# A change to a kernel

A Trainium2 kernel in Tile. Each change is traced through the code before it is run; then its result is given, and at the end why.

## The inputs

From the reference program:

~~~python
D_MODEL = 1024
BATCH = 1
SEQ = 512
DEPTH = 2
N_MIXERS = 4
MIX_WIDTH = D_MODEL
GROUP_WIDTH = MIX_WIDTH // N_MIXERS
S5_WIDTH = GROUP_WIDTH
S5_GROUP_CH = 16
S5_GROUPS = S5_WIDTH // S5_GROUP_CH
S5_STATE = 64
CONV_WIDTH = GROUP_WIDTH
CONV_K = 31
MLA_HEADS = 4
MLA_V_DIM = GROUP_WIDTH // MLA_HEADS
MLA_NOPE_DIM = MLA_V_DIM
MLA_ROPE_DIM = MLA_NOPE_DIM // 2
MLA_Q_RANK = GROUP_WIDTH
MLA_KV_RANK = GROUP_WIDTH // 2
GQA_HEADS = 4
GQA_KV_HEADS = 2
GQA_HEAD_DIM = GROUP_WIDTH // GQA_HEADS
D_FF = ((8 * D_MODEL // 3 + 127) // 128) * 128
FFN_CONV_K = 3
GRID_W = 64
Q_BLOCK = 128
ROPE_THETA = 10000.0
NORM_EPS = 1e-6
IN_SIZES = (S5_WIDTH, 2 * CONV_WIDTH, MLA_Q_RANK, MLA_KV_RANK, MLA_ROPE_DIM,
            GQA_HEADS * GQA_HEAD_DIM, GQA_KV_HEADS * GQA_HEAD_DIM, GQA_KV_HEADS * GQA_HEAD_DIM)
IN_COLS = sum(IN_SIZES)
IN_SPLIT_POINTS = tuple(int(v) for v in np.cumsum(IN_SIZES)[:-1])
kernel_name = 'hymba_style_s5_conformer_mla_gqa_encoder'
~~~

The reference program's inputs, by name, type and shape:

~~~text
x: float32 [1, 512, 1024]
attn_norm_g: float32 [2, 1024]
w_in: float32 [2, 1024, 1696]
s5_lam_re: float32 [2, 2, 16, 64]
s5_lam_im: float32 [2, 2, 16, 64]
s5_log_step: float32 [2, 2, 16]
s5_b_re: float32 [2, 2, 16, 64, 16]
s5_b_im: float32 [2, 2, 16, 64, 16]
s5_c_re: float32 [2, 2, 16, 16, 64]
s5_c_im: float32 [2, 2, 16, 16, 64]
s5_d: float32 [2, 256]
s5_w_glu: float32 [2, 256, 256]
s5_b_glu: float32 [2, 256]
conv_dw_w: float32 [2, 31, 256]
conv_dw_b: float32 [2, 256]
conv_ln_g: float32 [2, 256]
conv_ln_b: float32 [2, 256]
mla_q_norm_g: float32 [2, 256]
mla_w_uq: float32 [2, 256, 384]
mla_kv_norm_g: float32 [2, 128]
mla_w_ukv: float32 [2, 128, 512]
gqa_q_norm_g: float32 [2, 64]
gqa_k_norm_g: float32 [2, 64]
mix_norm_g: float32 [2, 4, 256]
w_out: float32 [2, 1024, 1024]
ffn_norm_g: float32 [2, 1024]
ffn_w_up: float32 [2, 1024, 5632]
ffn_conv_w: float32 [2, 3, 5632]
ffn_conv_b: float32 [2, 5632]
ffn_w_down: float32 [2, 2816, 1024]
final_norm_g: float32 [1024]
~~~

## The kernel

This version passes the check below. Parts that the changes do not touch are left out, as marked.

~~~python
import math
from contextlib import ExitStack
import concourse.bass as bass
import concourse.tile as tile
from concourse import mybir
from concourse._compat import with_exitstack
F32 = mybir.dt.float32
F32R = mybir.dt.float32r
I32 = mybir.dt.int32
AF = mybir.ActivationFunctionType
ALU = mybir.AluOpType
AX = mybir.AxisListType
PSUM = bass.MemoryType.PSUM
DRAM = bass.MemoryType.DRAM
P = 128
D = 1024
S = 512
L = 2
KT = D // P
DFF = 2816
NPAIR = DFF // P
PARTS = (6, 6, 6, 4)
OUTP = ((3,), (0, 1, 2))
CAPS = (3, 4, 4)
ORDER = ("SGMCpsgmyc", "SGMCsgmyc")
FAST = False
KEEPP = False
XPE = False
PE_TAPS = (0, 0)
EXPO = 'V'
NATIVE = ()
EARLY = (1, 0)
POST = False
CONV_PE = ((False, False), (False, False))
NOISE = 0.0
SEED = 0
EPS = 1e-6
G = 16
NS = 8
NC_ = S // NS
CK = 31
VEC = {}
_off = 0
for _n, _w in (
    ("attn_g", 8), ("ffn_g", 8), ("s5_d", 2), ("glu_b", 2), ("dw_w", 2 * CK), ("dw_t", 64), ("dw_b", 2),
    ("ln_g", 2), ("ln_b", 2), ("qn_g", 2), ("kvn_g", 1), ("gq_g", 1), ("gk_g", 1),
    ("mix_g", 8), ("fc_w", 3 * 2 * NPAIR), ("fc_b", 2 * NPAIR),
):
    VEC[_n] = (_off, _w)
    _off += _w
VECW = _off
CST = {}
_off = 0
for _n, _w in (
    ("ident", P), ("ones", P), ("blk", P), ("perm_g", P), ("perm_m", P),
    ("cos_g", S), ("sin_g", S), ("cos_m", S), ("sin_m", S), ("cmask", 64),
):
    CST[_n] = (_off, _w)
    _off += _w
CSTW = _off
NSLOT = 51
NBIG = 18
SLOTW = S + 3
XW = S + 32
S5W = 3 * G + 4 * G * 16
def _window(ap, dims, offset):
    return bass.AP(tensor=ap.tensor, offset=ap.offset + offset, ap=dims)
class _Ap:
    def __init__(self, base, chain, proto):
        self.base, self.chain, self.proto = base, chain, proto
    @property
    def shape(self):
        return self.proto.shape
    def _do(self, name, *a, **k):
        return _Ap(self.base, self.chain + ((name, a, k),), getattr(self.proto, name)(*a, **k))
    def __getitem__(self, i):
        return self._do("__getitem__", i)
    def rearrange(self, *a, **k):
        return self._do("rearrange", *a, **k)
    def bitcast(self, d):
        return self._do("bitcast", d)
    def window(self, dims, offset):
        return _Ap(self.base, self.chain + (("window", (dims, offset), {}),), _window(self.proto, dims, offset))
    def unsqueeze(self, d):
        return self._do("unsqueeze", d)
    def to_broadcast(self, s):
        return self._do("to_broadcast", s)
    def real(self):
        r = self.base.ap
        for name, a, k in self.chain:
            r = _window(r, *a) if name == "window" else getattr(r, name)(*a, **k)
        return r
class _Buf:
    def __init__(self, space, shape, dtype, words, ap=None):
        self.space, self.shape, self.dtype, self.words, self.ap = space, shape, dtype, words, ap
        self.writer, self.readers, self.users, self.at, self.cap = None, [], 0, None, None
class _Op:
    __slots__ = ("idx", "alts", "outs", "ins", "deps", "succ", "ndep", "ready", "rank", "bias", "eng", "done", "t0", "bufs")
def _free(ap):
    n = 1
    for d in ap.shape[1:]:
        n *= d
    return n
class _Plan:
    SETS = {"Exp": "exp", "Ln": "ln", "Tanh": "exp", "Sigmoid": "sig", "Silu": "silu", "Gelu_apprx_tanh": "gelu",
            "Sin": "silu"}
    def __init__(self, tc, pool, slots, banks, proto):
        self.tc, self.nc, self.pool = tc, tc.nc, pool
        self.slots, self.banks, self.proto = slots, banks, proto
        self.ops = []
        self.V, self.A, self.T, self.X, self.G = (_Eng(self, e) for e in ("V", "A", "T", "X", "G"))
        self.bias = 0
        self.made = 0
    def buf(self, space, shape, dtype, cap=None):
        words = 1
        for d in shape[1:]:
            words *= d
        if space != "ps":
            space = "t" if words <= 64 else "s" if words <= SLOTW else "b"
        b = _Buf(space, list(shape), dtype, words)
        b.cap = cap
        base = self.banks[0] if space == "ps" else self.proto
        return _Ap(b, (), self._view(base[:, :].bitcast(dtype), b))
    def _view(self, base, b):
        ap = base[0:b.shape[0], 0:b.words]
        if len(b.shape) > 2:
            names = "abcdef"[:len(b.shape) - 1]
            ap = ap.rearrange(f"p ({' '.join(names)}) -> p {' '.join(names)}",
                              **{c: s for c, s in zip(names, b.shape[1:])})
        return ap
    def _make(self, b):
        if b.space == "ps":
            b.ap = self._view(self.banks[b.at[1]], b)
            return
        cls, j = b.at
        self.made += 1
        t = self.pool.tile([128, b.words], b.dtype, tag=f"{cls}{j}", name=f"v{self.made}_{cls}{j}")
        b.ap = self._view(t, b)
    def fixed(self, ap):
        b = _Buf("fixed", list(ap.shape), None, 0, ap)
        return _Ap(b, (), ap)
    def add(self, alts):
# ... lines 143 to 145 left out
        for fn, a, k in alts[0][2] if alts[0][1] == "group" else [alts[0][1:4]]:
            op.outs += [z.base for z in (a[0], k.get("accum_out")) if isinstance(z, _Ap)]
            op.ins += [z.base for z in list(a[1:]) + list(k.values()) if isinstance(z, _Ap)]
            if fn == "matmul" and not k.get("start", True):
                op.ins.append(a[0].base)
        op.outs, op.ins = list(dict.fromkeys(op.outs)), list(dict.fromkeys(op.ins))
        deps = set()
        for b in op.ins:
            if b.writer is not None:
                deps.add(b.writer)
        for b in op.outs:
            if b.writer is not None:
                deps.add(b.writer)
            deps.update(b.readers)
# ... lines 160 to 164 left out
        op.deps = deps
        op.bias = self.bias
        for b in dict.fromkeys(op.ins + op.outs):
            b.users += 1
        self.ops.append(op)
        return op
    def tiled(self, mms):
        d = max(_cost("T", *m)[4] for m in mms) + 53.0 * (len(mms) - 1)
        return self.add([("T", "group", mms, {}, d, 0.0, 0.0)])
    def after(self, op, ap):
        op.deps.add(ap.base.writer)
    def run(self):
        ops = self.ops
        for op in ops:
            op.succ = []
            op.bufs = [b for b in dict.fromkeys(op.outs + op.ins) if b.space != "fixed"]
        for op in ops:
            for d in sorted(op.deps, key=lambda z: z.idx):
                d.succ.append(op)
        for op in reversed(ops):
            c = min(al[4] + al[5] for al in op.alts)
            m = c
            for s in op.succ:
                if op.alts[0][0] == "T" and s.alts[0][0] == "T" and s.outs[0] is op.outs[0]:
                    m = max(m, s.rank)
                else:
                    m = max(m, s.rank + c + 200.0)
            op.rank = m
        prio = [op.rank - self.BETA * op.idx + op.bias for op in ops]
        self.limit = dict(self.slots, ps=len(self.banks))
        ref, home = list(range(len(ops))), self.settle()
        best, self.spans = None, []
        for i in range(self.PASSES):
            got = self.forward(prio, ref, home, self.spans[-1] if i else None)
            self.spans.append(got[0])
            if best is None or got[0] < best[0]:
                best = got
            prio = self.backward(got[2], got[3])
            ref, home = got[1], {b: at[0] for b, at in got[5]}
        self.span, self.order = best[0], [ops[i] for i in best[1]]
        for op in ops:
            op.done, op.t0, op.eng = best[2][op.idx], best[4][op.idx], best[3][op.idx]
        for b, at in best[5]:
            b.at = at
    def settle(self):
# ... lines 210 to 213 left out
        for op in self.ops:
            for b in op.bufs:
                if b not in home:
                    home[b] = "b" if b.space == "s" and not left["s"] else b.space
                    left[home[b]] -= 1
                    if left[home[b]] < 0:
                        raise RuntimeError("the buffers do not fit: " + home[b])
            for b in op.bufs:
                users[b] -= 1
                if not users[b]:
                    left[home[b]] += 1
        return home
    def backward(self, fin, eng):
# ... lines 227 to 235 left out
        for op in ops:
            if not left[op.idx]:
                heapq.heappush(events, (eng[op.idx][5], 1, op.idx))
        n = 0
        while n < len(ops):
            for e in free:
                if free[e] > now + 1e-6 or not wait[e]:
                    continue
                _, i = heapq.heappop(wait[e])
# ... lines 245 to 253 left out
                for d in ops[i].deps:
# ... lines 255 to 257 left out
                    left[j] -= 1
                    if not left[j]:
                        heapq.heappush(events, (ready[j] + eng[j][5], 1, j))
            if n == len(ops):
                break
            if not any(free[e] <= now + 1e-6 and wait[e] for e in free):
                now = max(now, events[0][0])
            while events and events[0][0] <= now + 1e-6:
                _, k, i = heapq.heappop(events)
                if k:
                    heapq.heappush(wait[eng[i][0]], (-fin[i], i))
        return tail
    def forward(self, prio, ref, home, horizon):
# ... lines 271 to 279 left out
        users, where, kind, first, last = {}, {}, dict(home), {}, {}
# ... lines 281 to 313 left out
        def room(c, k, a, z):
            return z <= a or int(load[c][a:z].max()) + k <= limit[c]
# ... lines 316 to 346 left out
        def put(op):
            flex = len(op.alts) > 1
            for al in op.alts:
                bisect.insort(cand["F" if flex and al[0] == "V" else al[0]], (-prio[op.idx], op.idx, op, al))
# ... lines 351 to 353 left out
        while len(order) < n:
            progress = False
            for e in free:
# ... lines 357 to 359 left out
                for l in (("V", "F") if e == "V" else (e,)):
                    tries = 0
                    for z in cand[l]:
                        k = -z[0]
                        if bk is not None and k <= bk:
                            break
                        if e == "A":
                            st = self.act_of(z[3])
                            if st is not None and st != act_set:
                                k -= self.SWITCH
                                if bk is not None and k <= bk:
                                    continue
                        if tries > self.TRIES and z[2] is not ops[ref[head]]:
                            continue
                        got = fits(z[2])
                        if got is not None:
                            best, bk, bg = z, k, got
                        else:
                            tries += 1
                    if best is not None:
                        break
                if best is None:
                    continue
                progress = True
                op, al = best[2:]
                for z in op.alts:
                    l = cand["F" if len(op.alts) > 1 and z[0] == "V" else z[0]]
                    del l[bisect.bisect_left(l, (best[0], best[1]))]
                for b, c in bg:
                    if c != kind[b]:
                        load[kind[b]][first[b]:last[b] + 1] -= 1
                        load[c][first[b]:last[b] + 1] += 1
                        kind[b] = c
                    where[b] = (c, space[c].pop(0))
                    load[c][head:first[b]] += 1
                    if b.cap:
                        load[b.cap[0]][head:first[b]] += 1
                        held[b.cap[0]] = held.get(b.cap[0], 0) + 1
                started[pos[op.idx]] = True
                while head < n and started[head]:
                    head += 1
                for b in op.bufs:
                    u = users[b]
                    while u and started[u[-1]]:
                        u.pop()
                    z = u[-1] if u else head - 1
                    if z < last[b]:
                        load[kind[b]][max(0, z + 1):last[b] + 1] -= 1
                        if b.cap:
                            load[b.cap[0]][max(0, z + 1):last[b] + 1] -= 1
                        last[b] = z
                dur = al[4]
                if e == "A":
                    st = self.act_of(al)
                    if st is not None and st != act_set:
                        dur += 1300.0
                        act_set = st
# ... lines 417 to 425 left out
            if progress:
                hold[0] = self.HOLD
                continue
            if not events:
                hold[0] = 1e9
                continue
            now = max(now, events[0][0])
            while events and events[0][0] <= now + 1e-6:
                _, k, _, op = heapq.heappop(events)
                if k == 2:
# ... lines 436 to 451 left out
    PASSES = 10
    LAT = {("A", "V"): 140.0, ("V", "V"): 127.0, ("T", "V"): 196.0, ("T", "A"): 197.0, ("V", "A"): 200.0,
           ("A", "T"): 260.0, ("V", "T"): 256.0, ("A", "A"): 110.0, ("T", "T"): 12.0}
    WINDOW = 400
    NEAR = {"s": 4, "b": 1, "t": 1, "ps": 1}
    KEEP = {"s": 10, "b": 3, "t": 4, "ps": 2}
    SWITCH = 3000.0
    BETA = 50.0
    TRIES = 5
    HOLD = 60000.0
    def act_of(self, al):
        f = al[3].get("func") if "func" in al[3] else (al[2][2] if al[1] == "activation" else None)
        return None if f is None else self.SETS.get(str(f).split(".")[-1])
    def emit(self):
        eng = {"V": self.nc.vector, "A": self.nc.scalar, "T": self.nc.tensor, "X": self.nc.sync, "G": self.nc.gpsimd}
        def res(z):
            return z.real() if isinstance(z, _Ap) else z
        with self.tc.manual_schedule():
            for op in self.order:
                for b in op.outs:
                    if b.ap is None:
                        self._make(b)
                e, fn, a, k = op.eng[:4]
                for fn, a, k in a if fn == "group" else [(fn, a, k)]:
                    self.issued(op, getattr(eng[e], fn)(*[res(z) for z in a], **{n: res(z) for n, z in k.items()}))
    def issued(self, op, inst):
        pass
class _Eng:
    def __init__(self, plan, e):
        self._p, self._e = plan, e
    def __getattr__(self, fn):
        def call(*a, **k):
            return self._p.add([_cost(self._e, fn, a, k)])
        return call
def _psum(z):
    return isinstance(z, _Ap) and z.base.space == "ps"
def _cost(e, fn, a, k):
    n = _free(a[0])
# ... lines 490 to 513 left out
    elif e == "A":
        d = (65.0 if _psum(a[1]) else 95.0) + 0.82 * n
        if isinstance(k.get("bias"), _Ap):
            d += 90.0
        if isinstance(k.get("scale"), _Ap):
            d += 90.0
        if "accum_out" in k:
# ... lines 521 to 523 left out
    else:
        d = 470.0 if a[0].shape[0] == P and a[1].shape[0] == P else 640.0
        dma = max(90.0, a[0].shape[0] * n * 4 / 359.0)
    return (e, fn, a, k, d, (2000.0 + dma) if dma else 0.0, dma)
@with_exitstack
def trunk_kernel(
# ... lines 530 to 537 left out
    w_up: bass.AP,
    w_dn: bass.AP,
    vec: bass.AP,
    s5p: bass.AP,
    fin_g: bass.AP,
    cst: bass.AP,
    outT: bass.AP,
):
    nc = tc.nc
    const = ctx.enter_context(tc.tile_pool(name="const", bufs=1))
    psp = ctx.enter_context(tc.tile_pool(name="psp", bufs=1, space=PSUM))
    drp = ctx.enter_context(tc.tile_pool(name="drp", bufs=1, space=DRAM))
    uid = [0]
    def nm(s):
        uid[0] += 1
        return f"{s}{uid[0]}"
    c_sb = const.tile([P, CSTW], F32, name="c_sb")
    eps = const.tile([P, 1], F32, name="eps")
    xs_ = const.tile([P, KT, S], F32, name="xs_")
    fing_ = const.tile([P, KT], F32, name="fing_")
    vec_ = const.tile([P, L, VECW], F32, name="vec_")
    sums_ = const.tile([P, 2, P], F32R, name="sums_")
    slots = ctx.enter_context(tc.tile_pool(name="slots", bufs=1))
    banks = [psp.tile([P, S], F32, name=f"bank{i}") for i in range(8)]
    plan = _Plan(tc, slots, {"s": NSLOT, "b": NBIG, "t": 16}, banks, c_sb)
    V, A, T, X, GP = plan.V, plan.A, plan.T, plan.X, plan.G
    def sb(dtype=F32, shape=(P, S), cap=None):
        return plan.buf("sb", shape, dtype, cap)
    s2 = sb
    def b4(dtype=F32, shape=(P, 1024)):
        return sb(dtype, shape)
    def tiny(shape=(P, 1), dtype=F32):
        return sb(dtype, shape)
    def ps(shape=(P, S)):
        return plan.buf("ps", shape, F32)
    c_sb = plan.fixed(c_sb[:, :])
    X.dma_start(c_sb[:, 0:640], cst[:, 0:640])
    def cs(n):
        o, w = CST[n]
        return c_sb[:, o:o + w]
    ident, ones, blk, perm_g, perm_m = (cs(n) for n in ("ident", "ones", "blk", "perm_g", "perm_m"))
    cos_g, sin_g, cos_m, sin_m, cmask = (cs(n) for n in ("cos_g", "sin_g", "cos_m", "sin_m", "cmask"))
    ones_r, blk_r = plan.fixed(sums_[:, 0, :]), plan.fixed(sums_[:, 1, :])
    eps = plan.fixed(eps[:, :])
    V.memset(eps, EPS)
    V.tensor_copy(ones_r, ones)
    V.tensor_copy(blk_r, blk)
    x = [plan.fixed(xs_[:, k, :]) for k in range(KT)]
    for k in range(KT):
        X.dma_start(x[k], xT[k * P:(k + 1) * P, :])
    fing = plan.fixed(fing_[:, :])
    X.dma_start(fing, fin_g)
    vecs = {}
    def vcol(l, n, j=0):
        o, _ = VEC[n]
        return vecs[l][:, o + j:o + j + 1]
    def load_vec(l):
        vecs[l] = plan.fixed(vec_[:, l, :])
        X.dma_start(vecs[l], vec[l])
    def wget(src, n, cap=True):
        raw = sb(F32, (P, n), ("raw", CAPS[0]) if cap else None)
        hi = sb(F32R, (P, n), ("whi", CAPS[1]) if cap else None)
        lo = sb(F32R, (P, n), ("wlo", CAPS[2]) if cap else None)
        X.dma_start(raw, src)
        copy(hi, raw)
        V.tensor_sub(lo, raw, hi.bitcast(F32))
        return hi, lo
    def mm3(out, w, kts, xh, xl, stride, width, first=True, last=True):
        wh, wl = w
        n = len(kts)
        for i, k in enumerate(kts):
            sl = slice(i * stride, i * stride + width)
            T.matmul(out, wh[:, sl], xh[k], start=(first and i == 0), stop=False)
            T.matmul(out, wh[:, sl], xl[k], start=False, stop=False)
            T.matmul(out, wl[:, sl], xh[k], start=False, stop=(last and i == n - 1))
    def split2(src):
        t_ = b4(F32R, (P, 2, S))
        copy(t_[:, 0], src)
        V.tensor_sub(t_[:, 1], src, t_[:, 0].bitcast(F32))
        return t_
    def split(src):
        hi, lo = s2(F32R), s2(F32R)
        copy(hi, src)
        V.tensor_sub(lo, src, hi.bitcast(F32))
        return hi, lo
    def split_g(src, g):
        hi, lo = s2(F32R), s2(F32R)
        A.activation(hi, src, AF.Copy, scale=g)
        V.scalar_tensor_tensor(lo, src, g, hi.bitcast(F32), ALU.mult, ALU.subtract)
        return hi, lo
    def sumsq(tiles):
        acc = None
        for t in tiles:
            sq = s2()
            A.activation(sq, t, AF.Square)
            if acc is None:
                acc = sq
            else:
                V.tensor_add(acc, acc, sq)
        return acc
    def colsum(acc, mat=None):
        p_ = ps()
        if FAST:
            for i, t_ in enumerate(split(acc)):
                T.matmul(p_, ones_r if mat is None else mat, t_, start=(i == 0), stop=(i == 1))
        else:
            T.matmul(p_, ones if mat is None else blk, acc)
        return p_
    def rstd(acc, n, mat=None):
        return rstd_of(colsum(acc, mat), n)
    def rstd_pe(tiles, n):
        p_ = ps()
        for i, t in enumerate(tiles):
            sq = s2()
            A.activation(sq, t, AF.Square)
            T.matmul(p_, ones, sq, start=(i == 0), stop=(i == len(tiles) - 1))
        return rstd_of(p_, n)
    def rstd_of(p_, n):
        r = s2()
        A.activation(r, p_, AF.Ln, scale=1.0 / n, bias=eps)
        A.activation(r, r, AF.Exp, scale=-0.5)
        return r
    def evac_r(p_, r, keep=False):
        if r is None and keep:
            return p_
        o = s2()
        if r is None:
            copy(o, p_)
        else:
            V.tensor_mul(o, p_, r)
        return o
    def whole(t, n):
        return t[tuple(slice(None) for _ in range(n))]
    def copy(dst, src):
        plan.add([_cost("A", "copy", (dst, src), {}), _cost("V", "tensor_copy", (dst, src), {})])
    def mul(dst, src, col):
        plan.add([_cost("A", "activation", (dst, src, AF.Copy), {"scale": col}),
                  _cost("V", "tensor_scalar", (dst, src, col, None, ALU.mult), {})])
    s5w = {}
    x_d = [plan.fixed(drp.tile([P, XW], F32, name=f"x_d{j}")[:, :]) for j in range(2)]
    zero = tiny((P, 32))
    GP.memset(zero, 0.0)
    for j in range(2):
        X.dma_start(x_d[j][:, 0:CK // 2], zero[:, 0:CK // 2])
        X.dma_start(x_d[j][:, CK // 2 + S:], zero[:, CK // 2:])
    def s5_prep(l, bias=0.0):
        plan.bias = bias
        pl_ = tiny((P, 48))
        d1 = X.dma_start(pl_, s5p[l, :, 0:48])
        pp = b4()
        d2 = X.dma_start(pp, s5p[l, :, 48:])
        if l:
            plan.after(d1, x[KT - 1])
            plan.after(d2, x[KT - 1])
        lr, li, ls = (pl_[:, i * G:(i + 1) * G] for i in range(3))
        br, bi, cr, ci = (pp[:, i * 256:(i + 1) * 256].rearrange("p (g h) -> p g h", g=G) for i in range(4))
        sm = s2(shape=(P, 32, G))
        smi = tiny((P, G))
        cnt = [0]
        def t():
            cnt[0] += 1
            return sm[:, cnt[0] - 1, :]
        def expo(xin):
            E_ = GP if EXPO == 'G' else V
            xc, kf, r_, q, sc = t(), t(), t(), t(), t()
            E_.tensor_scalar(xc, xin, -87.0, 88.0, ALU.max, ALU.min)
            E_.tensor_scalar(kf, xc, 1.4426950408889634, 12582912.0, ALU.mult, ALU.add)
            E_.tensor_scalar(kf, kf, 12582912.0, None, ALU.subtract)
            E_.scalar_tensor_tensor(r_, kf, -0.693359375, xc, ALU.mult, ALU.add)
            E_.scalar_tensor_tensor(r_, kf, 2.12194440e-4, r_, ALU.mult, ALU.add)
            E_.tensor_scalar(q, r_, 1.0 / 5040.0, None, ALU.mult)
            for c in (720.0, 120.0, 24.0, 6.0, 2.0, 1.0):
                E_.scalar_tensor_tensor(q, q, 1.0 / c, r_, ALU.add, ALU.mult)
            E_.tensor_scalar(kf, kf, 127.0, 8388608.0, ALU.add, ALU.mult)
            E_.tensor_copy(smi.bitcast(I32), kf)
            E_.tensor_copy(sc, smi)
            E_.tensor_mul(q, q, sc)
            return q, sc
        plan.bias = bias
        q, sc = expo(ls)
        step = t()
# ... lines 719 to 734 left out
        A.activation(sn, ang, AF.Sin)
        A.activation(hs, ang, AF.Sin, scale=0.5)
        V.scalar_tensor_tensor(cm1, hs, -2.0, hs, ALU.mult, ALU.mult)
        V.scalar_tensor_tensor(a1m, cm1, 1.0, em1, ALU.add, ALU.mult)
# ... lines 739 to 814 left out
        def dram(n, w=4 * P, p=P):
            return plan.fixed(drp.tile([p, w], F32, name=nm(n))[:, :])
# ... lines 817 to 819 left out
        for q4 in range(4):
            gs = slice(4 * q4, 4 * q4 + 4)
            def bcast(e, m):
                return (e[:, gs, :].unsqueeze(3).to_broadcast([P, 4, NS, 16]),
                        m[:, gs, :].unsqueeze(2).to_broadcast([P, 4, NS, 16]))
            def cmul(er, ei, es, mr, md, ms, neg):
                o_r, o_i, t1 = (sb(shape=(P, 4, NS, 16)) for _ in range(3))
                V.tensor_tensor(o_r, *bcast(es, mr), ALU.mult)
                V.tensor_tensor(o_i, *bcast(er, md), ALU.mult)
                V.tensor_tensor(t1, *bcast(ei, ms), ALU.mult)
                V.tensor_tensor(o_i, o_i, o_r, ALU.add)
                V.tensor_tensor(o_r, o_r, t1, ALU.add if neg else ALU.subtract)
                return o_r, o_i
            plan.bias = 0.0
            yield
            plan.bias = bias
            wri = cmul(ex[:, 0, 0], ex[:, 0, 1], es[:, 0], bb[:, 0], bds[:, 0], bds[:, 1], False)
            for c_ in range(2):
                p_ = ps()
                for gi in range(4):
                    T.transpose(p_[:, gi * P:(gi + 1) * P], wri[c_][:, gi].rearrange("p s h -> p (s h)"), ident)
                wt = sb()
                copy(wt, p_)
                X.dma_start(wt_d[c_][q4], wt)
            plan.bias = 0.0
            yield
            plan.bias = bias
            gri = cmul(ex[:, 1, 0], ex[:, 1, 1], es[:, 1], cr, cds[:, 0], cds[:, 1], True)
            for c_ in range(2):
                X.dma_start(g_d[c_][q4], gri[c_].rearrange("p g s h -> p (g s h)"))
            bm = sb(shape=(P, 2, 4, 64))
            plan.after(GP.memset(bm, 0.0), gri[0])
            kp, kc = ps((P, 2, NS, 16)), ps((P, 4, 16))
            for c_ in range(2):
                copy(bm[0:64, c_, :, 0:16], bb[0:64, c_, gs, :])
# ... lines 855 to 869 left out
            for e in range(2):
                X.dma_start(k_d[q4][16 * e:16 * e + 16, :],
                            kq[64 * e:64 * e + 16].rearrange("p r l h -> p (r l h)"))
        plan.bias = 0.0
        s5w[l] = (wt_d, g_d, k_d, sct)
    def s5_front(l, up):
        wt_d, g_d, k_d, sct = s5w[l]
        u_d = plan.fixed(whole(drp.tile([NS, 256, NC_], F32, name=f"u_d{l}"), 3))
        for j in range(2):
            X.dma_start(u_d[:, P * j:P * j + P, :].rearrange("s h c -> h s c"), up[j])
        U = sb(shape=(P, G, NC_))
        X.dma_start(U, u_d.rearrange("s (h g) c -> (s h) g c", g=G))
        vv = []
        for hf in range(2):
            vv.append(sb(shape=(P, 2, 8, NC_)))
            for c_ in range(2):
                p_ = ps((P, 8, NC_))
                for q4 in range(2):
                    w_ = sb(shape=(P, 4, P))
# ... lines 889 to 894 left out
    def s5_scan(l, vv, hf):
        gs = slice(8 * hf, 8 * hf + 8)
        sc = s5w[l][3][:, :, :, gs, :]
        v5 = vv.rearrange("p c g (b i) -> p c g b i", i=8)
# ... lines 899 to 932 left out
    def s5_out(l, U, st):
        wt_d, g_d, k_d, sct = s5w[l]
        y_d = plan.fixed(whole(drp.tile([NS, 256, NC_], F32, name=f"y_d{l}"), 3))
# ... lines 936 to 994 left out
    def rope(src, perm, cos, sin):
        p_ = ps()
        T.matmul(p_, perm, src)
        t1, t2 = s2(), s2()
        V.tensor_mul(t1, src, cos)
        V.tensor_mul(t2, p_, sin)
        V.tensor_add(t1, t1, t2)
        return t1
    def vt_heads(vf):
        p_ = ps((P, 4, P))
        for kb in range(4):
            T.transpose(p_[:, kb, :], vf[:, kb * P:(kb + 1) * P], ident)
        v_ = s2(F32, (P, 4, P))
        copy(v_, p_)
        return [v_[:, :, 0:64], v_[:, :, 64:128]]
# ... lines 1010 to 1034 left out
        o_ = ps()
# ... lines 1036 to 1052 left out
    def group_norm(l, grp, y):
        r = rstd(sumsq(y), 256)
        out = []
        for j in range(2):
            m = s2()
            V.scalar_tensor_tensor(m, y[j], vcol(l, "mix_g", 2 * grp + j), r, ALU.mult, ALU.mult)
            out.append(split(m))
        return out
    def prenorm(l, g):
        xs = [split_g(x[k], vcol(l, g, k)) for k in range(KT)]
        r = rstd(sumsq(x), D)
        return [s_[0] for s_ in xs], [s_[1] for s_ in xs], r
    def mixing(l):
# ... lines 1066 to 1079 left out
        def proj(mt):
            p_ = ps()
            if l == 0 and mt in EARLY + NATIVE:
                w = sb(F32, (P, KT * P), ("raw", CAPS[0]))
                X.dma_start(w, w_in[l, mt])
                for k in range(KT):
                    T.matmul(p_, w[:, k * P:k * P + P], (xg if mt in EARLY else xn)[k], start=(k == 0), stop=(k == KT - 1))
                return p_, r if mt in EARLY else None
            split_x()
            w = wget(w_in[l, mt], KT * P)
            mm3(p_, w, range(KT), xh, xl, P, P)
            return p_, r if l else None
        def split_x():
            if not xh:
                hl = [split(xn[k]) for k in range(KT)]
                xh.extend(t_[0] for t_ in hl)
                xl.extend(t_[1] for t_ in hl)
        def conv_in():
            e["conv"] = []
            for j in range(2):
                val = evac_r(*proj(2 * j), True)
                gate = evac_r(*proj(2 * j + 1), True)
                g_, v_ = s2(), s2()
                A.activation(g_, gate, AF.Sigmoid)
                V.tensor_mul(v_, val, g_)
                val = v_
                e["conv"].append(val)
        def s5_in():
            e["up"] = []
            for j in range(2):
                u_ = s2(shape=(P, NS, NC_))
                p_, rr = proj(4 + j)
                u_v, p_ = u_.rearrange("p s c -> p c s")[:, :, ::-1], p_.rearrange("p (c s) -> p c s", s=NS)
                if rr is None:
                    copy(u_v, p_)
                else:
                    V.tensor_tensor(u_v, p_, rr.rearrange("p (c s) -> p c s", s=NS), ALU.mult)
                e["up"].append(u_)
        def gqa_in():
            e["k"] = evac_r(*proj(8), True)
            e["q"] = [evac_r(*proj(6 + j), True) for j in range(2)]
            e["v"] = evac_r(*proj(9))
        def mla_in():
            split_x()
            e["qlat"] = [evac_r(*proj(10 + j), KEEPP) for j in range(2)]
            e["kvlat"] = evac_r(*proj(12), KEEPP)
            raw, w = sb(F32, (P, KT, P), ("raw", CAPS[0])), sb(F32R, (P, KT, P), ("whi", CAPS[1]))
            X.dma_start(raw, w_in[l, 13].rearrange("p (k c) -> p k c", k=KT))
            copy(w[:, :, 0:64], raw[:, :, 0:64])
            V.tensor_sub(w[:, :, 64:128], raw[:, :, 64:128], w[:, :, 0:64].bitcast(F32))
            p_ = ps()
            T.matmul(p_, w[:, 0, :], xh[0], start=True, stop=False)
            for k in range(KT):
                T.matmul(p_[0:64], w[:, k, 0:64], xl[k], start=False, stop=False)
            for k in range(1, KT):
                T.matmul(p_, w[:, k, :], xh[k], start=False, stop=(k == KT - 1))
            kpe, kt1 = s2(), s2()
            copy(kt1[0:64], p_[64:128])
# ... lines 1138 to 1141 left out
        def prep():
            if l == 0:
                for _ in s5_prep(0):
                    pass
        def scan():
            e["U"], vv, e["u_d"] = s5_front(l, e["up"])
            e["st"] = [s5_scan(l, vv[hf], hf) for hf in range(2)]
        def s5_end():
            st_y = s5_out(l, e["U"], e["st"])
            e[0] = s5_tail(l, e["u_d"], st_y, wget(w_glu[l], 512, False))
        def gqa():
            gq = tiny()
            V.tensor_scalar(gq, vcol(l, "gq_g"), 64.0 ** -0.5, None, ALU.mult)
            qs, ks = [], []
            gvt = vt_heads(e["v"])
            for j in (2, 0, 1):
                t_ = e["k"] if j == 2 else e["q"][j]
                rq = rstd(sumsq([t_]), 64, blk_r)
                qn = s2()
                V.scalar_tensor_tensor(qn, t_, gq if j < 2 else vcol(l, "gk_g"), rq, ALU.mult, ALU.mult)
                hl = split2(rope(qn, perm_g, cos_g, sin_g))
                for hh in range(2):
                    src = slice(64 * hh, 64 * hh + 64)
                    if j < 2:
                        q_ = s2(F32R)
# ... lines 1167 to 1169 left out
                    else:
                        k_ = b4(F32R, (P, 2, S))
                        for d_ in (slice(0, 64), slice(64, 128)):
                            X.dma_start(k_[d_].bitcast(F32), hl[src].bitcast(F32))
                        ks.append(k_)
            e[3] = []
            for j in range(2):
                def scores(p_, hh, qb, j=j):
                    lhs = qs[2 * j + hh][:, qb * P:(qb + 1) * P]
                    T.matmul(p_, lhs, ks[j][:, 0], start=True, stop=False)
                    T.matmul(p_, lhs, ks[j][:, 1], start=False, stop=True)
                e[3].append(attend(scores, [gvt[j], gvt[j]]))
        def mla():
            qlat, kvlat, kpe = e["qlat"], e["kvlat"], e["kpe"]
            rql = rstd(sumsq(qlat), 256)
            rkv = rstd(sumsq([kvlat]), 128)
            gm = tiny((P, 2))
            o, _ = VEC["qn_g"]
            V.tensor_scalar(gm, vecs[l][:, o:o + 2], 96.0 ** -0.5, None, ALU.mult)
            qlh, qll = zip(*[split_g(qlat[j], gm[:, j:j + 1]) for j in range(2)])
            kvh, kvl = split_g(kvlat, vcol(l, "kvn_g"))
            wuq = wget(w_uq[l], 768, False)
            wukv = wget(w_ukv[l], 512, False)
            mq = []
            for m in range(3):
                p_ = ps()
                mm3(p_, (wuq[0][:, m * P:], wuq[1][:, m * P:]), [0, 1], qlh, qll, 384, P)
                mq.append(evac_r(p_, rql))
            mkv = []
            for m in range(4):
                p_ = ps()
                mm3(p_, (wukv[0][:, m * P:], wukv[1][:, m * P:]), [0], [kvh], [kvl], P, P)
                mkv.append(evac_r(p_, rkv))
            qpe = split2(rope(mq[2], perm_m, cos_m, sin_m))
# ... lines 1204 to 1212 left out
            for pr in range(2):
# ... lines 1214 to 1216 left out
                for hh in range(2):
                    h = 2 * pr + hh
                    src = slice(64 * hh, 64 * hh + 64)
                    q_, k_ = b4(F32R, (P, 2, S)), b4(F32R, (P, 2, S))
                    X.dma_start(q_[0:64].bitcast(F32), qn[src].bitcast(F32))
# ... lines 1222 to 1226 left out
                def scores(p_, hh, qb, qt=qt, kt_=kt_):
                    lh, ll = (qt[hh][0:96, c_, qb * P:(qb + 1) * P] for c_ in range(2))
                    T.matmul(p_, lh, kt_[hh][0:96, 0], start=True, stop=False)
                    T.matmul(p_, lh, kt_[hh][0:96, 1], start=False, stop=False)
                    T.matmul(p_, ll, kt_[hh][0:96, 0], start=False, stop=True)
                e[2].append(attend(scores, mvt[2 * pr:2 * pr + 2]))
        def conv():
            cv = []
            o, ot = VEC["dw_w"][0], VEC["dw_t"][0]
            for j in range(2):
                if not CONV_PE[l][j]:
                    acc = s2()
                    def tap(k, j=j):
                        z = o + CK * j + k
                        return vecs[l][:, z:z + 1]
                    A.activation(acc, e["conv"][j], AF.Identity, scale=tap(CK // 2), bias=vcol(l, "dw_b", j))
                    for k in range(CK):
                        d_ = k - CK // 2
                        a0, a1 = max(0, -d_), S - max(0, d_)
                        if d_:
                            V.scalar_tensor_tensor(acc[:, a0:a1], e["conv"][j][:, a0 + d_:a1 + d_], tap(k), acc[:, a0:a1],
                                                   ALU.mult, ALU.add)
                    cv.append(acc)
                    continue
                wt = b4(shape=(P, 16, 2, 32))
# ... lines 1252 to 1254 left out
                X.dma_start(x_d[j][:, CK // 2:CK // 2 + S], e["conv"][j])
                p_ = ps()
                for gg in range(2):
                    win = [s2(shape=(P, S + 3)) for _ in range(4)]
                    for i in range(4):
                        X.dma_start(win[i], x_d[j].window([[XW, 16], [4, 8], [1, S + 3]], XW * (32 * i + 16 * gg)))
                    for f_ in range(4):
                        plan.tiled([("matmul", (p_[32 * i:32 * i + 32], wt[:, 4 * i + f_, gg, :], win[i][:, f_:f_ + S]),
                                     {"start": gg + f_ == 0, "stop": gg + f_ == 4}) for i in range(4)])
                acc = s2()
                A.activation(acc, p_, AF.Identity, bias=vcol(l, "dw_b", j))
                cv.append(acc)
            cs = s2()
            V.tensor_add(cs, cv[0], cv[1])
            p_ = colsum(cs)
            for j in range(2):
                V.scalar_tensor_tensor(cv[j], p_, -1.0 / 256.0, cv[j], ALU.mult, ALU.add)
            rc = rstd(sumsq(cv), 256)
            e[1] = []
            for j in range(2):
                V.tensor_mul(cv[j], cv[j], rc)
                y_ = s2()
                A.activation(y_, cv[j], AF.Silu, scale=vcol(l, "ln_g", j), bias=vcol(l, "ln_b", j))
                e[1].append(y_)
        steps = dict(C=conv_in, S=s5_in, G=gqa_in, M=mla_in, p=prep, s=scan, y=s5_end, g=gqa, m=mla, c=conv)
        for n in ORDER[l]:
            steps[n]()
        for grps in OUTP:
            n = 2 * len(grps)
            m_ = [t_ for grp in grps for t_ in group_norm(l, grp, e[grp])]
            mh, ml = zip(*m_)
            for m in range(KT):
                w = wget(w_out[l, m, :, 2 * P * grps[0]:2 * P * grps[-1] + 2 * P], n * P)
                p_ = ps()
                mm3(p_, w, range(n), mh, ml, P, P)
                V.tensor_add(x[m], x[m], p_)
    def ffn(l, side):
        xh, xl, r = prenorm(l, "ffn_g")
        fw, _ = VEC["fc_w"]
        fb, _ = VEC["fc_b"]
        def up_tile(i):
            w = wget(w_up[l, i], KT * P)
            p_ = ps()
            mm3(p_, w, range(KT), xh, xl, P, P)
            u = evac_r(p_, r)
            def cw(k):
                return vecs[l][:, fw + 3 * i + k:fw + 3 * i + k + 1]
            y = s2()
            A.activation(y, u, AF.Identity, scale=cw(1), bias=vecs[l][:, fb + i:fb + i + 1])
            V.scalar_tensor_tensor(y[:, 1:S], u[:, 0:S - 1], cw(0), y[:, 1:S], ALU.mult, ALU.add)
            V.scalar_tensor_tensor(y[:, 0:S - 1], u[:, 1:S], cw(2), y[:, 0:S - 1], ALU.mult, ALU.add)
            return y
        def pair(j):
            g_ = up_tile(2 * j)
            u_ = up_tile(2 * j + 1)
            A.activation(g_, g_, AF.Silu)
            V.tensor_mul(g_, g_, u_)
            return split(g_)
        prods = []
        base = 0
        def down(k0, n):
            ph = {k: prods[k0 + k][0] for k in range(n)}
            pl = {k: prods[k0 + k][1] for k in range(n)}
            for m in range(KT):
                w = wget(w_dn[l, m, :, k0 * P:(k0 + n) * P], n * P)
                p_ = ps()
                mm3(p_, w, range(n), ph, pl, P, P)
                V.tensor_add(x[m], x[m], p_)
        pend = None
        for n in PARTS:
            for j in range(n):
                prods.append(pair(base + j))
                next(side, None)
                if j == 1 and pend is not None:
                    down(*pend)
                    pend = None
            if pend is not None:
                down(*pend)
            pend = (base, n)
            base += n
        down(*pend)
        for _ in side:
            pass
    X.dma_start(c_sb[:, 640:], cst[:, 640:])
    for l in range(L):
        load_vec(l)
        mixing(l)
        ffn(l, s5_prep(l + 1, -1e6) if l + 1 < L else iter(()))
    r = rstd(sumsq(x), D)
    for k in range(KT):
        o_ = s2()
        V.scalar_tensor_tensor(o_, x[k], fing[:, k:k + 1], r, ALU.mult, ALU.mult)
        X.dma_start(outT[k * P:(k + 1) * P, :], o_)
    plan.run()
    plan.emit()
def _prep(inputs):
    import numpy as np
    f = {k: np.asarray(v) for k, v in inputs.items()}
    a = {}
    a["xT"] = np.ascontiguousarray(f["x"][0].T)
    def tiles(w, cols):
        l, k, _ = w.shape
        n = cols.size // P
        t = w[:, :, cols].reshape(l, k // P, P, n, P)
        return np.ascontiguousarray(t.transpose(0, 3, 2, 1, 4).reshape(l, n, P, k))
    hg = np.arange(256).reshape(16, 16).T.reshape(-1)
    cols = []
    o_u, o_c, o_ql, o_kv, o_kp, o_q, o_k, o_v = 0, 256, 768, 1024, 1152, 1184, 1440, 1568
    for j in range(2):
        cols += list(o_c + 128 * j + np.arange(128))
        cols += list(o_c + 256 + 128 * j + np.arange(128))
    cols += list(o_u + hg)
    cols += list(o_q + np.arange(256)) + list(o_k + np.arange(128)) + list(o_v + np.arange(128))
    cols += list(o_ql + np.arange(256)) + list(o_kv + np.arange(128))
    sw = np.arange(32).reshape(2, 2, 8)[:, ::-1].reshape(-1)
    cols += list(o_kp + np.concatenate([np.arange(32), sw, np.arange(32), sw]))
    a["w_in"] = tiles(f["w_in"], np.array(cols))
    hd = np.arange(384).reshape(4, 96)
    c = np.concatenate([hd[:, :64].reshape(-1), hd[:, 64:].reshape(-1)])
    a["w_uq"] = np.ascontiguousarray(
        f["mla_w_uq"][:, :, c].reshape(L, 2, P, 384).transpose(0, 2, 1, 3).reshape(L, P, 768))
    hd = np.arange(512).reshape(4, 128)
    c = np.concatenate([hd[:, :64].reshape(-1), hd[:, 64:].reshape(-1)])
    a["w_ukv"] = np.ascontiguousarray(f["mla_w_ukv"][:, :, c])
    a["w_glu"] = np.ascontiguousarray(
        f["s5_w_glu"][:, hg][:, :, hg].reshape(L, 2, P, 256).transpose(0, 2, 1, 3).reshape(L, P, 512))
    rows = np.concatenate([hg, np.arange(256, 1024)])
    a["w_out"] = tiles(f["w_out"][:, rows], np.arange(D))
    c = np.arange(2 * DFF).reshape(2, NPAIR, P).transpose(1, 0, 2).reshape(-1)
    a["w_up"] = tiles(f["ffn_w_up"], c)
    a["w_dn"] = tiles(f["ffn_w_down"], np.arange(D))
    def colv(v):
        return v.reshape(L, -1, P).transpose(0, 2, 1)
    dw = np.zeros((L, 32, 256), np.float32)
    dw[:, :CK] = f["conv_dw_w"]
    parts = {
        "attn_g": colv(f["attn_norm_g"]),
        "ffn_g": colv(f["ffn_norm_g"]),
# ... lines 1393 to 1401 left out
        "gq_g": np.tile(f["gqa_q_norm_g"], (1, 2))[:, :, None],
        "gk_g": np.tile(f["gqa_k_norm_g"], (1, 2))[:, :, None],
# ... lines 1404 to 1408 left out
    def dp(v):
        return v.transpose(0, 1, 3, 2).reshape(L, P, G)
    ls = np.repeat(f["s5_log_step"][:, :, None, :], 64, axis=2).reshape(L, P, G)
    def bm(v):
        return v.transpose(0, 1, 3, 2, 4).reshape(L, P, 256)
    def cm(v):
        return v.transpose(0, 1, 4, 2, 3).reshape(L, P, 256)
    a["s5p"] = np.ascontiguousarray(np.concatenate(
        [dp(f["s5_lam_re"]), dp(f["s5_lam_im"]), ls, bm(f["s5_b_re"]), bm(f["s5_b_im"]),
         cm(f["s5_c_re"]), cm(f["s5_c_im"])], axis=2))
    a["fin_g"] = np.ascontiguousarray(f["final_norm_g"].reshape(KT, P).T)
    def tables(rd):
        m = rd // 4
        inv = np.float32(10000.0) ** (-np.arange(m, dtype=np.float32) / np.float32(m))
        tok = np.arange(S)
        row, col = (tok // 64).astype(np.float32), (tok % 64).astype(np.float32)
        ang = np.concatenate([np.tile(inv[:, None] * row, (2, 1)), np.tile(inv[:, None] * col, (2, 1))])
        sg = np.tile(np.repeat(np.array([-1.0, 1.0], np.float32), m), 2)
        n = P // rd
        return np.tile(np.cos(ang), (n, 1)), np.tile(np.sin(ang) * sg[:, None], (n, 1))
    def perm(rd):
        m = rd // 4
        idx = np.arange(P).reshape(-1, 2, m)[:, ::-1].reshape(-1)
        q = np.zeros((P, P), np.float32)
        q[idx, np.arange(P)] = 1.0
        return q
    cg, sg_ = tables(64)
    cm_, sm_ = tables(32)
    b_ = np.kron(np.eye(2, dtype=np.float32), np.ones((64, 64), np.float32))
    cst = {"ident": np.eye(P, dtype=np.float32), "ones": np.ones((P, P), np.float32), "blk": b_,
           "perm_g": perm(64), "perm_m": perm(32), "cos_g": cg, "sin_g": sg_, "cos_m": cm_, "sin_m": sm_,
           "cmask": np.kron(np.eye(32, dtype=np.float32).reshape(2, 16, 32).transpose(1, 0, 2).reshape(16, 64),
                            np.ones((8, 1), np.float32))}
    a["cst"] = np.ascontiguousarray(np.concatenate([cst[n] for n in CST], axis=1).astype(np.float32))
    return a
_INS = ["xT", "w_in", "w_uq", "w_ukv", "w_glu", "w_out", "w_up", "w_dn", "vec", "s5p", "fin_g", "cst"]
def kernel(**inputs):
# ... lines 1446 to 1449 left out
    from concourse.bass_utils import run_bass_kernel_spmd as _run
    nc = _bacc.Bacc("TRN2", target_bir_lowering=False, num_devices=1)
    laid = _prep(inputs)
    arrays, args = {}, []
    for name in _INS:
        arr = laid[name]
        arrays[f"in_{name}_dram"] = arr
        args.append(nc.dram_tensor(f"in_{name}_dram", arr.shape, _mybir.dt.from_np(arr.dtype), kind="ExternalInput").ap())
    args.append(nc.dram_tensor("out_dram", (D, S), _mybir.dt.float32, kind="ExternalOutput").ap())
# ... lines 1459 to 1464 left out
~~~

## The check

Each version is built for the chip and then run in the instruction-level simulator with its race detector on. The run must end, and the outputs must be finite and agree with the reference within bounds. A version can fail by a data race, a semaphore race, a deadlock, NaN or inf, wrong values, a read of memory that it has not written, or a refusal by the build. The simulator fills memory that was never written with NaN and refuses most reads of bytes that still belong to an earlier tile. Tile gives a tile its slot at its first write; tiles of one tag take their slots in the order in which the code first writes them, while other ready work may be reordered; a deadlock over slots is found when the kernel is built.

## Change 1, to the kernel above

~~~diff
--- before.py
+++ after.py
@@ -29,9 +29,9 @@
 PE_TAPS = (0, 0)
 EXPO = 'V'
 NATIVE = ()
-EARLY = (1, 0)
+EARLY = (4, 5)
 POST = False
-CONV_PE = ((False, False), (False, False))
+CONV_PE = ((True, False), (False, False))
 NOISE = 0.0
 SEED = 0
 EPS = 1e-6
@@ -602,14 +602,15 @@
         copy(hi, raw)
         V.tensor_sub(lo, raw, hi.bitcast(F32))
         return hi, lo
-    def mm3(out, w, kts, xh, xl, stride, width, first=True, last=True):
+    def mm3(out, w, kts, xh, xl, stride, width, cols=slice(0, S)):
         wh, wl = w
+        xh, xl = ({k: z[k][:, cols] for k in kts} for z in (xh, xl))
         n = len(kts)
         for i, k in enumerate(kts):
             sl = slice(i * stride, i * stride + width)
-            T.matmul(out, wh[:, sl], xh[k], start=(first and i == 0), stop=False)
+            T.matmul(out, wh[:, sl], xh[k], start=(i == 0), stop=False)
             T.matmul(out, wh[:, sl], xl[k], start=False, stop=False)
-            T.matmul(out, wl[:, sl], xh[k], start=False, stop=(last and i == n - 1))
+            T.matmul(out, wl[:, sl], xh[k], start=False, stop=(i == n - 1))
     def split2(src):
         t_ = b4(F32R, (P, 2, S))
         copy(t_[:, 0], src)
@@ -628,7 +629,7 @@
     def sumsq(tiles):
         acc = None
         for t in tiles:
-            sq = s2()
+            sq = s2(shape=t.shape)
             A.activation(sq, t, AF.Square)
             if acc is None:
                 acc = sq
@@ -636,7 +637,7 @@
                 V.tensor_add(acc, acc, sq)
         return acc
     def colsum(acc, mat=None):
-        p_ = ps()
+        p_ = ps(acc.shape)
         if FAST:
             for i, t_ in enumerate(split(acc)):
                 T.matmul(p_, ones_r if mat is None else mat, t_, start=(i == 0), stop=(i == 1))
@@ -653,7 +654,7 @@
             T.matmul(p_, ones, sq, start=(i == 0), stop=(i == len(tiles) - 1))
         return rstd_of(p_, n)
     def rstd_of(p_, n):
-        r = s2()
+        r = s2(shape=p_.shape)
         A.activation(r, p_, AF.Ln, scale=1.0 / n, bias=eps)
         A.activation(r, r, AF.Exp, scale=-0.5)
         return r
@@ -1320,6 +1321,29 @@
                 p_ = ps()
                 mm3(p_, w, range(n), ph, pl, P, P)
                 V.tensor_add(x[m], x[m], p_)
+        def finish(k0, n):
+            ph = {k: prods[k0 + k][0] for k in range(n)}
+            pl = {k: prods[k0 + k][1] for k in range(n)}
+            H = S // 2
+            ws = [wget(w_dn[l, m, :, k0 * P:(k0 + n) * P], n * P, False) for m in range(KT)]
+            r_ = None
+            for h in range(2):
+                cols = slice(H * h, H * h + H)
+                xf = []
+                for m in range(KT):
+                    p_ = ps((P, H))
+                    mm3(p_, ws[m], range(n), ph, pl, P, P, cols)
+                    xf.append(s2(shape=(P, H)))
+                    V.tensor_add(xf[m], x[m][:, cols], p_)
+                s_ = colsum(sumsq(xf))
+                if r_ is not None:
+                    A.activation(tiny(), r_[:, 0:1], AF.Ln)
+                r_ = rstd_of(s_, D)
+                for m in range(0, KT, 2):
+                    o_ = s2(shape=(P, 2, H))
+                    for i in range(2):
+                        V.scalar_tensor_tensor(o_[:, i], xf[m + i], fing[:, m + i:m + i + 1], r_, ALU.mult, ALU.mult)
+                    X.dma_start(outT[m * P:(m + 2) * P, cols].rearrange("(m p) t -> p m t", m=2), o_)
         pend = None
         for n in PARTS:
             for j in range(n):
@@ -1332,7 +1356,10 @@
                 down(*pend)
             pend = (base, n)
             base += n
-        down(*pend)
+        if l + 1 < L:
+            down(*pend)
+        else:
+            finish(*pend)
         for _ in side:
             pass
     X.dma_start(c_sb[:, 640:], cst[:, 640:])
@@ -1340,11 +1367,6 @@
         load_vec(l)
         mixing(l)
         ffn(l, s5_prep(l + 1, -1e6) if l + 1 < L else iter(()))
-    r = rstd(sumsq(x), D)
-    for k in range(KT):
-        o_ = s2()
-        V.scalar_tensor_tensor(o_, x[k], fing[:, k:k + 1], r, ALU.mult, ALU.mult)
-        X.dma_start(outT[k * P:(k + 1) * P, :], o_)
     plan.run()
     plan.emit()
 def _prep(inputs):
~~~

### Trace

1. The hunks, in order.
- `EARLY = (4, 5)` moves the single-weight fp32 projection of layer 0 from tiles 1 and 0 to the two s5 tiles. It touches `proj`, `s5_in` and `conv_in`.
- `CONV_PE = ((True, False), ...)` turns on the PE convolution for layer 0, j = 0. It touches `x_d[0]`, `wt`, eight `win` buffers and one bank.
- `mm3` loses `first`/`last` and gains `cols`.
- `sumsq`, `colsum` and `rstd_of` take their shapes from their inputs.
- `finish` is new: eight weight pairs, half-width PSUM views, `xf`, `r_`, `o_` and stores to `outT`.
- The last `down` becomes `finish` for l = 1, and the old final norm is removed.

2. EARLY in `s5_in`. `proj(4)` at l = 0 satisfies `mt in EARLY + NATIVE`, loads one raw weight and runs eight matmuls. k = 0 has `start=True` and k = 7 has `stop=True`. It returns `p_, r`. Does the consumer apply `r`? `if rr is None: copy(...)` is skipped, and `V.tensor_tensor(u_v, p_, rr.rearrange(...), ALU.mult)` runs, the branch that layer 1 takes through `r if l else None`. One operand is in PSUM and one in SBUF, which VectorE may read together. Where `xg`, `xn` and `r` are formed is left out in `mixing`. The selection `(xg if mt in EARLY else xn)` keys on the tuple rather than on fixed tile numbers.

3. EARLY in `conv_in`. Tiles 0 and 1 now go through `split_x()` and `mm3`, and return `None` for r at l = 0. `evac_r(p_, None, True)` then returns the bank itself. `A.activation(g_, gate, AF.Sigmoid)` reads PSUM, and `V.tensor_mul(v_, val, g_)` has one PSUM input. Do more banks stay live? In order S, G, M, C, three gqa banks may stay held while `val` and `gate` hold two, so five of eight; j = 0 finishes before j = 1 in program order. Is `xh` filled? `split_x` runs inside every non-early `proj`, first in `gqa_in`, and only once. Closed by `if not xh`.

4. PE convolution: who writes `x_d[0]`? Pads cover columns 0:15 and 527:544 (`zero[:, 15:]` is 17 columns wide). `X.dma_start(x_d[j][:, CK // 2:CK // 2 + S], ...)` covers 15:527. All 544 columns are written. The windows keep `self.base`, so `add` gives each the writer dependency, and the emitted pattern sits on the same DRAM tensor. Largest address in a row: 4·7 + 514 = 542, below 544. Rows: i = 3, gg = 1 starts at 112 and takes 16, ending at 127. In bounds. The pattern repeats source bytes, which the Trainium skill's DMA rules allow for a source.

5. Values of that convolution. Partition 8c+g of `win[i]` at shift `f_` holds row 32i+16gg+c from column 4g+f_. Column t of the output therefore sees x at t + tap − 15, with tap = 4g+f_. `cmask` is the 32×32 identity, laid out so that row c, block gg marks column 16gg+c, repeated eight times. That puts the product on output row 32i+16gg+c, as required. Tap 31 needs a zero weight: `dw = np.zeros((L, 32, 256))` with only `[:CK]` filled supplies it. The lines forming `wt` from `dw_t` are left out (part of `conv`); the width 64 agrees with 2·4·4·2 columns.

6. PSUM flags. gg = 0, f_ = 0 gives `start`; the middle trips give neither flag; gg = 1, f_ = 3 gives `gg + f_ == 4`, which is `stop`. Could one group's start clear another's bits? Outputs are `p_[32*i:32*i+32]`, one quadrant each. The Trainium skill on PSUM states that the clear covers the bank times the quadrants written, and that groups in different quadrants of one bank are independent. All use K = 128, so there are no different row tiles. Start partitions 0/32/64/96 are the legal column tiles. `tiled` supplies tuples that `emit` unpacks as a group. Nothing fails here.

7. Space. `win` has 515 words, 2060 bytes, class "s" because `words <= SLOTW`. Tags that host it grow from 2048 to 2080 bytes with 32-byte padding. At most eight grow: 256 bytes. Constants: `c_sb` 11008, `eps` 32, `xs_` 16384, `fing_` 32, `vec_` 2752 (341 columns twice, padded), `sums_` 1024; total 31232. "s": 51·2048 = 104448. "b": 18·4096 = 73728, taking 1024 words each. Sum 209408, leaving about 3,400 of about 212,800. The sixteen "t" tags hold up to 256 bytes each, but the visible ones are 192, 128, 64 or 32 bytes. After 256 more bytes, about 3,150 remain, about 197 per "t" tag, above every visible "t" buffer. It fits on the printed lines, with a thin margin.

8. `mm3`. The generator's iterable `(xh, xl)` is evaluated at once, on the parameters, before the names are rebound. Printed callers pass lists, tuples or dicts indexed by the members of `kts`, with [128, 512] entries, so `[:, 0:512]` is the whole tile. No printed caller passes `first` or `last`. `s5_tail` is left out.

9. Shapes. `ps(acc.shape)` yields the old [128, 512] for old callers, gqa's tiles, `cv` and `cs` among them. For `xf` it yields [128, 256], a view of the first half of one bank.

10. `finish`, arguments (18, 4). Was everything before added? At the last part, j = 1 triggers `down(12, 6)`; pend becomes (18, 4). So `x[m]` lacks only pairs 18..21, and `xf[m] = x[m][:, cols] + p_` completes it. Weights are 512 words, class "s": sixteen hi/lo, eight product tiles, eight `xf` and a few temporaries, under 51. First trip h = 0, m = 0: 4·3 matmuls, the first `start`, the last `stop`. Last trip h = 1, m = 7 uses columns 256:512 of the same tiles. No capped weights are held, so the eight pairs do not meet `CAPS`.

11. Norm and stores. `colsum` sums eight squares over partitions, and `rstd_of(s_, D)` divides by 1024 with `eps`, as removed code did. At h = 1 `A.activation(tiny(), r_[:, 0:1], AF.Ln)` reads the previous written, positive `r_`, giving a finite unused value. `o_` is [128, 2, 256], and the destination rearranges to p, m, t of the same shape. Rows m·128..(m+2)·128 for m = 0, 2, 4, 6 and two column halves tile the output once, with no overlap. `fing` is loaded at the start and tracked. The removed block leaves no consumer behind, and Tile generates the waits.

12. Weighing. No fault found. The riskiest new access is the overlapping `x_d[0].window(...)` read, closed by the three writes covering all 544 columns and by the shared base. Remaining doubt lies in the thin SBUF margin and the unseen lines of `conv` and `s5_tail`. The forecast is a pass.

Verdict before the run: it passes the check (chance of passing: 79 in 100).

### Result

The version passed the check.

## Why change 1 passed

A near version produced NaN or inf:

~~~text
NonfiniteError: dt.float32@v1361_s42_7502_set:[[512, 128], [1, 1]]_acted has 55 nan elements, 42.96875%
~~~

From that version to this one:

~~~diff
--- before.py
+++ after.py
@@ -630,5 +630,5 @@
         acc = None
         for t in tiles:
-            sq = s2()
+            sq = s2(shape=t.shape)
             A.activation(sq, t, AF.Square)
             if acc is None:
@@ -638,5 +638,5 @@
         return acc
     def colsum(acc, mat=None):
-        p_ = ps()
+        p_ = ps(acc.shape)
         if FAST:
             for i, t_ in enumerate(split(acc)):
@@ -655,5 +655,5 @@
         return rstd_of(p_, n)
     def rstd_of(p_, n):
-        r = s2()
+        r = s2(shape=p_.shape)
         A.activation(r, p_, AF.Ln, scale=1.0 / n, bias=eps)
         A.activation(r, r, AF.Exp, scale=-0.5)
@@ -1330,5 +1330,5 @@
             for h in range(2):
                 cols = slice(H * h, H * h + H)
-                xf, acc = [], None
+                xf = []
                 for m in range(KT):
                     p_ = ps((P, H))
@@ -1336,18 +1336,13 @@
                     xf.append(s2(shape=(P, H)))
                     V.tensor_add(xf[m], x[m][:, cols], p_)
-                s_ = ps((P, H))
-                for m in range(KT):
-                    sq = s2(shape=(P, H))
-                    A.activation(sq, xf[m], AF.Square)
-                    T.matmul(s_, ones, sq, start=(m == 0), stop=(m == KT - 1))
-                mark = tiny()
-                A.activation(mark, xh[0][:, 0:1].bitcast(F32) if r_ is None else r_[:, 0:1], AF.Ln)
-                r_ = s2(shape=(P, H))
-                A.activation(r_, s_, AF.Ln, scale=1.0 / D, bias=eps)
-                A.activation(r_, r_, AF.Exp, scale=-0.5)
-                for m in range(KT):
-                    o_ = s2(shape=(P, H))
-                    V.scalar_tensor_tensor(o_, xf[m], fing[:, m:m + 1], r_, ALU.mult, ALU.mult)
-                    X.dma_start(outT[m * P:(m + 1) * P, cols], o_)
+                s_ = colsum(sumsq(xf))
+                if r_ is not None:
+                    A.activation(tiny(), r_[:, 0:1], AF.Ln)
+                r_ = rstd_of(s_, D)
+                for m in range(0, KT, 2):
+                    o_ = s2(shape=(P, 2, H))
+                    for i in range(2):
+                        V.scalar_tensor_tensor(o_[:, i], xf[m + i], fing[:, m + i:m + i + 1], r_, ALU.mult, ALU.mult)
+                    X.dma_start(outT[m * P:(m + 2) * P, cols].rearrange("(m p) t -> p m t", m=2), o_)
         pend = None
         for n in PARTS:
~~~

The easiest place to break is the added marker `A.activation(tiny(), r_[:, 0:1], AF.Ln)`, whose result nothing reads. The passing version runs it only under `if r_ is not None:`, so it is skipped at h = 0. At h = 1 it reads the previous `r_`, which `rstd_of` wrote with `A.activation(r, r, AF.Exp, scale=-0.5)`: positive values, so Ln is finite.

The near version issued the marker on both trips and at h = 0 read `xh[0][:, 0:1].bitcast(F32)`. There `xh` is the hi half of `prenorm`, made by `split_g` as x times a gain; nothing makes it positive, and Ln of a negative number is NaN.

The message fits. Its pattern `[[512, 128], [1, 1]]` is one column of a 512-word tile in an `s` slot, as `xh[0]` is. `mark` is one word of class `t`, and `r_` is 256 words wide. 55 of 128 is 42.96875%, so likely 55 rows were negative. The message does not name the source variable.

The deciding rule, that the simulator stops on a NaN in an activation's result even if nothing reads it, comes from the message. The other differences (summing squares before one matmul, paired stores) play no part in this NaN.

On a chip. No chip run of this version is shown, and a pass in the simulator leaves that open.

The trace in hindsight. The forecast was right. Step 11 decided it: the marker at h = 1 "reads the previous written, positive `r_`, giving a finite unused value". It did not quote the guard that skips h = 0, and step 12 ranked the `x_d[0].window(...)` read as riskier.

The recount agrees: 31232 bytes of constants, about 3,400 left, 544 columns, last window address 542.

The pass settles, for the simulator, the doubts over the SBUF margin and over the left-out lines of `conv`, `s5_tail` and the start of `mixing`, on which steps 2, 5, 7 and 8 partly rested.

To carry over. When an activation is added whose result is unused, check the sign of its input on every trip, the first included: Ln of a signed tile gives NaN, and the simulator stopped on it though nothing reads the output.
